# A change to a kernel

A Trainium2 kernel in raw Bass. Each change is traced through the code before it is run; then its result is given, and at the end why.

## The inputs

From the reference program:

~~~python
D_MODEL = 1024
BATCH = 1
SEQ = 256
DEPTH = 1
DEC_BATCH = 8
DEC_SEQ = 1
PAST_LEN = 256
PAGE_SIZE = 128
H_A = 4
DK_A = 128
DV_A = 128
W_A = H_A * DV_A
HGRN_CHUNK = 64
H_B = 4
DK_B = 64
DV_B = 2 * DK_B
QK_B = H_B * 2 * DK_B
W_B = H_B * DV_B
Q_BLOCK = 128
NEG_INF = -1e30
N_EXPERTS = 32
TOP_K = 4
D_FF = D_MODEL
SWIGLU_LIMIT = 7.0
SWIGLU_ALPHA = 1.702
MOE_BLOCK = 128
EPS = 1e-6
IN_SPLITS = (W_A, 2 * W_A, 3 * W_A, 4 * W_A, 4 * W_A + QK_B, 4 * W_A + 2 * QK_B,
             4 * W_A + 2 * QK_B + W_B, 4 * W_A + 2 * QK_B + W_B + D_MODEL)
D_IN = 4 * W_A + 2 * QK_B + W_B + 2 * D_MODEL
kernel_name = 'hgrn2_diffattn_moe_decoder_step'
~~~

The reference program's inputs, by name, type and shape:

~~~text
x_prompt: float32 [1, 256, 1024]
x_sample: float32 [8, 1, 1024]
cache_k: float32 [1, 20, 128, 4, 128]
cache_v: float32 [1, 20, 128, 4, 128]
state_hgrn: float32 [1, 8, 4, 128, 128]
page_table: int32 [8, 2]
c_prompt: float32 [1, 1024]
c_sample: float32 [8, 1024]
w_mod: float32 [1, 1024, 6144]
b_mod: float32 [1, 6144]
g_pre_mix: float32 [1, 1024]
g_post_mix: float32 [1, 1024]
g_pre_ffn: float32 [1, 1024]
g_post_ffn: float32 [1, 1024]
w_in: float32 [1, 1024, 5632]
hgrn_lb: float32 [2, 512]
g_hgrn: float32 [1, 4, 128]
lam_q1: float32 [1, 64]
lam_k1: float32 [1, 64]
lam_q2: float32 [1, 64]
lam_k2: float32 [1, 64]
g_subln: float32 [1, 128]
w_proj_a: float32 [1, 512, 1024]
w_proj_b: float32 [1, 512, 1024]
w_out: float32 [1, 1024, 1024]
w_router: float32 [1, 1024, 32]
b_router: float32 [1, 32]
w_gate_up: float32 [1, 32, 1024, 2048]
b_gate_up: float32 [1, 32, 2048]
w_down: float32 [1, 32, 1024, 1024]
b_down: float32 [1, 32, 1024]
~~~

## The kernel

This version passes the check below. Parts that the changes do not touch are left out, as marked.

~~~python
# ... lines 1 to 3 stand in the diff
import concourse.bass as bass
from concourse import mybir
F32 = mybir.dt.float32
BF16 = mybir.dt.bfloat16
I32 = mybir.dt.int32
U32 = mybir.dt.uint32
ALU = mybir.AluOpType
ACT = mybir.ActivationFunctionType
AX = mybir.AxisListType.X
P = 128
D = 1024
KC = D // P
TP = 256
NS = 8
T = TP + NS
NCH = 3
# ... lines 20 to 27 left out
E = 32
TOPK = 4
M = 32
MAXB = E + T * TOPK // M + 1
LIMIT = 7.0
ALPHA = 1.702
SIG_MAX = 1.0 / (1.0 + math.exp(-ALPHA * LIMIT))
EPS = 1e-6
LAM_INIT = 0.2
# ... lines 37 to 46 stand in the diff
                ("sbias", PAST + 1), ("pair", 32), ("selt", NS), ("maps", 2), ("lamc", 2), ("valid", 2)]
CONST = {}
_at = 0
for _n, _w in CONST_WIDTHS:
    CONST[_n] = (_at, _w)
    _at += _w
NCONST = _at
def constants():
    c = np.zeros((P, NCONST), np.float32)
    def put(name, a):
        at, w = CONST[name]
        c[: a.shape[0], at:at + w] = a
    p = np.arange(P)
    put("ident", np.eye(P))
    put("ones", np.ones((P, P)))
# ... lines 62 to 92 left out
UNITS = [("sc", i) for i in range(4)]
_mods = [("mod", g, k) for g in (1, 2) for k in range(KC)]
MODS_AFTER = 4 * [0] + 4 * [1] + 6 * [2] + 8 * [0]
for _i, _u in enumerate(IN_ORDER):
    for _half in range(2):
        UNITS.append(("in", _u, _half))
        _n = MODS_AFTER[2 * _i + _half]
# ... lines 100 to 103 left out
AUX_ORDER = ["vt"] + [f"xt{k}" for k in range(KC)] + """
# ... lines 105 to 108 left out
AUX_ORDER += "lp sm0 lc sm1 xs rt2 xa0 xa1 l0 rt0 xb0 xb1 l1 rt1".split()
CHUNKS = [2, 0, 1]
AUX = {n: i for i, n in enumerate(AUX_ORDER)}
PROJ_ORDER = [n for u in IN_ORDER for n in IN_NAMES[u]]
PROJ = {n: i for i, n in enumerate(PROJ_ORDER)}
NPROJ = len(PROJ_ORDER)
def build(nc, a, o):
    ctx = ExitStack()
    with ctx:
        def sb(name, shape, dt=F32):
            return ctx.enter_context(nc.sbuf_tensor(name, shape, dt))
        sems = {}
        def S(name):
# ... lines 122 to 128 stand in the diff
        at = 12 * SLOT
        for n, w in (("x", NCH * D), ("gates", 2 * KC * T), ("agT", H * T), ("va", 2 * W), ("vb", 2 * W), ("vas", W),
                     ("vbs", W), ("lamv", 256), ("cT", KC * 32), ("vrows", P), ("VTs", 72), ("VT", P)):
            low[n] = big[:, at:at + w]
            at += w
        assert at <= 9 * UNIT, at
        x = low["x"].rearrange("p (c d) -> p c d", c=NCH)
# ... lines 136 to 141 left out
        lamv = low["lamv"].rearrange("p (i n) -> p i n", i=4)
        cT = low["cT"].rearrange("p (k r) -> p k r", k=KC)
# ... lines 144 to 153 stand in the diff
        tok = sb("tok", [P, W])
        biases = sb("biases", [96, 2 * D], BF16)
        sel = sb("sel", [96, E], BF16)
        zeros = sb("zeros", [96, P], BF16)
        small = sb("small", [P, 672])
        A1 = sb("A1", [P, KC, 9])
        SH1 = sb("SH1", [P, KC, 9])
        A2 = sb("A2", [P, KC, 9])
        SH2 = sb("SH2", [P, KC, 9])
        tab = sb("tab", [1, E + 2], I32)
        used_tab = sb("used_tab", [1, E], I32)
        pgt = sb("pgt", [1, NS * NPG], I32)
# ... lines 166 to 169 left out
        def C(name, rows=P):
            at, w = CONST[name]
# ... lines 172 to 182 left out
        at = base + 4096 + H * T
        KT_ = late[:, at:at + H * T].rearrange("p (h t) -> p h t", h=H)
        ET_rows = late_tile(6, 2 * W).rearrange("p (c n) -> p c n", c=2)
        pa_tile = [late[:, base + 4096:base + 4096 + SLOT].rearrange("p (h n) -> p h n", h=H),
# ... lines 187 to 216 left out
        sh_pieces = late[:, 0:4 * SLOT].rearrange("p (i k n) -> p i k n", i=4, k=2)
# ... lines 218 to 222 left out
        wr = sb("wr", [P, KC, E])
# ... lines 224 to 238 left out
        at = 0
        for n, w in (("ssq", 3), ("rs", 3), ("lb", 12), ("omlb", 4), ("lam", 8), ("egl", 16), ("nm", 16),
                     ("l", 16), ("r", 16), ("snm", 1), ("sl", 1), ("sr", 1), ("top", 24), ("idx", 24),
                     ("idf", 24), ("ge", 12), ("gs", 3), ("gr", 3), ("g", 12), ("grel", 12),
                     ("nb", 32), ("incl", 32), ("cmp", 32), ("first", NCH), ("y2", 6), ("vaT", 32), ("vbT", 32),
                     ("osa", 32), ("osb", 32), ("gsl", 1), ("coef", 1), ("s2", 6), ("rs2", 3), ("lcon", 2 * E)):
            sm[n] = (at, w)
            at += w
        assert at <= 672, at
        def sv(n, lo=0, hi=None, rows=P, r0=0):
            s, w = sm[n]
            return small[r0:rows, s + lo:s + (w if hi is None else hi)]
        mo = {}
# ... lines 252 to 266 stand in the diff
        mask = cst[:, dead + 896:dead + 992].rearrange("p (c e) -> p c e", c=NCH)
        lg = cst[:, dead + 992:dead + 1088].rearrange("p (c e) -> p c e", c=NCH)
        picked = cst[:, dead + 1088:dead + 1472].rearrange("p (c k e) -> p c k e", c=NCH, k=TOPK)
        place = mo["Pm"].rearrange("p (c e) -> p c e", c=NCH)
        mo["eqG"] = cst[:, dead + 1088:dead + 1472]
        mo["Pg"] = cst[:, dead + 512:dead + 608]
        x1_last = modf[:, 0:D]
        squares = cst[:, dead:dead + 512]
        ffn_scale = [(0, 768, attf), (768, D, C("sbias")[:, 0:256])]
# ... lines 276 to 282 stand in the diff
            return tile[32 * j + 32 - NS:32 * j + 32, :].rearrange("t (u w) -> t u w", u=4)
        def own_cols_of(rows, j):
            return rows.rearrange("t (u g w) -> t g u w", u=4, g=4)[:, j]
        def x1_of(c):
            return x1_last if c == 1 else G[:, 1, :]
# ... lines 288 to 305 stand in the diff
            return PB[5 + (AUX[name] + 1) % 3]
        rows_of = [P, P, NS]
        def after_unit(n):
            u = UNITS[n]
            if u[0] == "mod":
# ... lines 311 to 313 left out
            if u[0] == "in" and u[1] == FIRST:
                return "aux_full", AUX["r4"] + 1
# ... lines 316 to 324 left out
        @block.sync
# ... lines 326 to 343 stand in the diff
                             (vrows[VC + 8:VC + 72, :], a["c_sample"].rearrange("a (k p) -> (a k) p", p=P)),
                             (cst[:, 0:P + E], a["consts"][:, 0:P + E])):
                sp.dma_start(dst, src).then_inc(S("small_loaded"), 16)
            sp.dma_start(x[:, 0:2, :], a["x_prompt"][0].rearrange("(c p) d -> p c d", p=P)).then_inc(S("x_loaded"), 16)
            for n, u in enumerate(UNITS):
                if n >= 4:
                    sem, value = after_unit(n - 4)
                    sp.wait_ge(S(sem), value)
# ... lines 352 to 354 left out
                if u[0] == "mod":
                    src = wmod[:, u[2], u[1] * 2048:(u[1] + 1) * 2048]
                elif u[0] == "sc":
                    src = wmod[:, 2 * u[1]:2 * u[1] + 2, D:2 * D]
                    dst = dst.rearrange("p (k n) -> p k n", k=2)
                elif u[0] == "in":
                    src = win[:, :, u[1] * 512 + u[2] * 256:u[1] * 512 + (u[2] + 1) * 256]
                    dst = dst.rearrange("p (k n) -> p k n", k=KC)
                elif u[0] == "pb":
# ... lines 364 to 368 left out
                    dst = dst.rearrange("p (k n) -> p k n", k=2)
# ... lines 370 to 376 stand in the diff
                    load_unit(0)
                    sp.wait_ge(S("out_stored"), 32)
                    sp.wait_ge(S("oa_gated"), 1)
                    load_unit(8)
            sp.wait_ge(S("merge_full"), 2 * KC)
            sp.wait_ge(S("st_stored"), 16)
            for h in range(2):
                sp.wait_ge(S(f"s0_{h}_stored"), 32)
            for n in range(1, 4):
                load_unit(n)
            sp.wait_ge(S("merge_free"), 2 * KC)
            load_unit(7)
            load_unit(6)
            sp.wait_ge(S("wo_half_used"), 1)
            load_unit(4)
            sp.wait_ge(S("yo_full"), 5)
            load_unit(5)
            sp.wait_ge(S("x_spilled"), 16 * 5)
            sp.wait_ge(S("h2_ready"), 2)
# ... lines 396 to 416 stand in the diff
                cols = slice(j * 256, (j + 1) * 256)
                sp.dma_start(x1r[32 * j:32 * j + NS, 2, 0:256], x_spill[TP:T, cols]).then_inc(S("x1_back"), 16)
                sp.dma_start(g2r[32 * j:32 * j + NS, 1, 0:256], g_rows[1, 1:9, cols]).then_inc(S("g2_loaded"), 16)
            for j in range(2):
                sp.wait_ge(S("final_ready"), 3)
                sp.dma_start(o[1][:, 0, j * 256:(j + 1) * 256], outr[32 * j:32 * j + NS, 2, 0:256]
                             ).then_inc(S("samples_stored"), 16)
            sp.wait_ge(S("samples_stored"), 64)
        @block.gpsimd
        def _(pool):
            pool.dma_start(pgt[0:1, :], a["page_table"].rearrange("(a b) n -> a (b n)", a=1)).then_inc(S("pg_loaded"), 16)
            pool.dma_start(mod[0:4, 0, :].rearrange("j (s n) -> j s n", s=2),
# ... lines 429 to 435 stand in the diff
                pool.dma_start(mod[32 * j:32 * j + 9, 1:3, :], src).then_inc(S("bmod_loaded"), 16)
            for i, n in enumerate(("lam_q1", "lam_k1", "lam_q2", "lam_k2")):
                pool.dma_start(lamv[:, i, :], bass.AP(a[n].tensor, 0, [[0, P], [1, 64]])).then_inc(S("lam_loaded"), 16)
            pool.dma_start(bias_f[:, 0:2 * D], a["b_gate_up"][0]).then_inc(S("bias_loaded"), 16)
            for j in range(4):
                g = a["g_post_mix"] if j < 2 else a["g_post_ffn"]
                src = bass.AP(g.tensor, (j % 2) * 512, [[0, 32], [1, 512]])
                pool.dma_start(gpost[32 * j:32 * j + 32, :], src).then_inc(S("gpost_loaded"), 16)
            for j in range(2):
                src = bass.AP(a["g_pre_ffn"].tensor, j * 512, [[0, 32], [1, 512]])
                pool.dma_start(gpre[32 * j:32 * j + 32, :], src).then_inc(S("gpost_loaded"), 16)
            pool.dma_start(wr[:, :, :], a["w_router"][0].rearrange("(k p) e -> p k e", p=P)).then_inc(S("wr_loaded"), 16)
# ... lines 448 to 451 left out
            def pages(b, dst, cache, sem):
                for g in range(NPG):
                    page = pool.value_load(pgt[0:1, b * NPG + g:b * NPG + g + 1], min_val=0,
                                           max_val=a["cache_k"].shape[1] - 1)
# ... lines 456 to 488 left out
            for which, (g, first) in enumerate(((1, 0), (2, 2), (1, 2), (2, 0))):
                for i in range(2):
                    j = first + i
                    pool.dma_start(g_rows[which, :, i * 512:(i + 1) * 512],
                                   mod[32 * j:32 * j + 9, g, :]).then_inc(S("rows_stored"), 16)
# ... lines 494 to 499 left out
            pool.memset(wide[:, 2 * D:3 * D], 0.0).then_inc(S("zeroed"), 1)
# ... lines 501 to 517 left out
            for j in range(4):
                pool.dma_start(own_cols_of(x_spill[TP:T, :], j), own_rows(sx1, j)).then_inc(S("x_spilled"), 16)
            pool.wait_ge(S("x1_half"), 2)
            pool.dma_start(x_spill[0:P, :], x1_of(0)).then_inc(S("x_spilled"), 16)
            pool.wait_ge(S("x1_half"), 4)
            pool.dma_start(x_spill[P:TP, :], x1_last).then_inc(S("last_spilled"), 16)
# ... lines 524 to 531 stand in the diff
                                   ).then_inc(S("bdown_loaded"), 16)
        @block.tensor
        def _(pe):
            def begin(name):
                if AUX[name] >= 3:
                    pe.wait_ge(S("aux_free"), AUX[name] - 2)
                return aux(name)
            def full(mm):
                mm.then_inc(S("aux_full"), 1)
            def unit(*key):
                n = UNIT_AT[key]
                pe.wait_ge(S(f"piece{n % 4}_landed"), 16 * (n // 4 + 1))
# ... lines 544 to 553 left out
            def first_bias(bank, kind):
                pe.wait_ge(S("bmod_loaded"), 16)
                for j in range(4):
                    pe.matmul(bank[32 * j:32 * j + 32, 0:256], ident[0:4, j:j + 1].to_broadcast([4, 32]),
                              mod[0:4, 0, kind * 256:(kind + 1) * 256], start=True, stop=False,
# ... lines 559 to 562 left out
            def first_mods(bank, i, kind):
                if i == 0 and kind == 0:
                    first_bias(bank, kind)
# ... lines 566 to 572 stand in the diff
                        mm = pe.matmul(bank[32 * j:32 * j + 32, 0:256], cT[:, 2 * i + k, :], w[:, k, j * 256:(j + 1) * 256],
                                       start=False, stop=(i == 3 and k == 1))
# ... lines 575 to 581 left out
            def first_cols(name, kind):
                pe.wait_ge(S("mod_free" if kind == 0 else "sc_rows"), 1)
                bank = begin(name)
                for q in range(2):
                    mm = tr(bank[:, q * P:(q + 1) * P], mod[:, 0, kind * 256 + q * P:kind * 256 + (q + 1) * P])
# ... lines 587 to 739 left out
            def outer(pair, b):
                banks = [begin(f"ou{2 * pair + i}{b}") for i in range(2)]
                pe.wait_ge(S("aux_free"), AUX["kks"] + 1)
# ... lines 743 to 767 left out
            def out_b(h):
                bank = begin(f"ob{h}")
                pe.wait_ge(S("aux_free"), AUX[f"pt{h}"] + 1)
# ... lines 771 to 819 left out
            def logit_const_parts():
                bank = begin("lp")
                pe.wait_ge(S("wr_loaded"), 32)
                pe.wait_ge(S("aux_free"), AUX["mt1"] + 1)
# ... lines 824 to 868 left out
            def branch(name, src, first):
                for s in range(KC):
                    if first + s == 2:
                        head_sums("a", ETf)
# ... lines 873 to 879 stand in the diff
                        pe.wait_ge(S("merge_free"), i - 3)
# ... lines 881 to 888 left out
            branch("pa", OA, KC)
# ... lines 890 to 912 left out
            def samples_T():
                bank = begin("xs")
                pe.wait_ge(S("h2_ready"), 1)
# ... lines 916 to 918 left out
            def sample_logits():
# ... lines 920 to 922 left out
                for q in range(2):
                    for j in range(4):
                        at = (4 * q + j) * E
# ... lines 926 to 975 left out
            cols = [GU[:, c * E:(c + 1) * E] for c in range(NCH)]
# ... lines 977 to 982 left out
                pe.matmul(cols[c], C("ones", 32), mask[0:32, 2, :], start=True, stop=False, tile_position=(0, 0))
# ... lines 984 to 991 left out
            pe.matmul(sums, C("ones", 32), mask[0:32, 2, :], start=True, stop=False, tile_position=(0, 0))
# ... lines 993 to 995 left out
            pe.matmul(cols[1], C("tri"), mask[:, 1, :], start=False, stop=True).then_inc(S("counts_full"), 1)
            pe.matmul(sums, C("ones"), mask[:, 1, :], start=False, stop=True).then_inc(S("counts_full"), 1)
            def down_biases():
                pe.wait_ge(S("bdown_loaded"), 16 * 8)
                pe.wait_ge(S("gate_T_ready"), 1)
                for c in range(2):
                    for half in range(2):
                        for j in range(4):
                            rows = slice(32 * j, 32 * j + 32)
                            pe.matmul(acc(c, half)[rows, :], gate_T[rows, c * E:(c + 1) * E], b_down[half][rows, :],
                                      start=False, stop=False, tile_position=(32 * j, 32 * j))
                for j in range(4):
                    rows = slice(32 * j, 32 * j + 32)
# ... lines 1009 to 1011 left out
            def groups(row):
                return row.rearrange("p (t u h j c) -> p t j h u c", t=2, u=2, h=2, j=2)
            def gather():
# ... lines 1015 to 1019 left out
                for j in range(4):
                    rows = slice(32 * j, 32 * j + 32)
# ... lines 1022 to 1025 left out
            def scatter_prompt(last, chunks=(0, 1)):
                for c in chunks:
                    for half in range(2):
                        rows = slice(64 * half + 32 * c, 64 * half + 32 * c + 32)
# ... lines 1030 to 1032 left out
            def scatter_samples(last):
                for j in range(4):
                    rows = slice(32 * j, 32 * j + 32)
                    mm = pe.matmul(ACC2[32 * j:32 * j + NS, 0:256], mo["PgT"][rows, TP:T],
                                   mo["y"][rows, (j % 2) * 256:(j % 2 + 1) * 256], start=False, stop=last,
                                   tile_position=(32 * j, 32 * j))
                mm.then_inc(S("scattered"), 1)
            def gates_T():
                for c in range(2):
                    for j in range(4):
                        pe.matmul(GU[32 * j:32 * j + 32, c * P:(c + 1) * P], mo["Pg"][:, c * M:(c + 1) * M],
                                  ident, start=True, stop=True, tile_position=(0, 32 * j))
                for j in range(4):
                    mm = pe.matmul(GU[32 * j:32 * j + 32, TP:T], mo["Pg"][0:32, 2 * M:3 * M], C("selt", 32),
                                   start=True, stop=True, tile_position=(0, 32 * j))
                mm.then_inc(S("gates_turned"), 1)
            def gate_up(e, b):
                    pe.wait_ge(S("xT_ready"), b + 1)
                    pe.wait_ge(S("pgT_ready"), b + 1)
# ... lines 1052 to 1065 stand in the diff
                    pe.wait_ge(S("y_ready"), b + 1)
                    gather()
                    scatter_prompt(False)
                    scatter_samples(False)
                    pe.wait_ge(S("pg_ready"), b + 1)
                    pe.wait_ge(S("gu_free"), b + 1)
# ... lines 1072 to 1092 stand in the diff
            pe.wait_ge(S("h2_ready"), NCH)
            gather()
            pe.wait_ge(S("aux_free"), AUX["rt1"] + 1)
# ... lines 1096 to 1119 left out
            for j in range(4):
                rows = slice(64 * (j // 2), 64 * (j // 2) + 64)
# ... lines 1122 to 1125 left out
            for c in range(2):
                for half in range(2):
                    rows = slice(64 * half, 64 * half + 64)
# ... lines 1129 to 1136 left out
        def _(act):
# ... lines 1138 to 1162 left out
            for k in range(KC):
                act.wait_ge(S("aux_full"), AUX[f"xt{k}"] + 1)
                act.wait_ge(S("aux_free"), AUX[f"xt{k}"])
# ... lines 1166 to 1175 left out
            def prompt_exp(h, m):
                i = 2 * h + m
                act.wait_ge(S("s_ready"), i + 1)
                for q, (lo, hi) in enumerate(((0, P), (P, 3 * P))):
# ... lines 1180 to 1182 left out
            def take_rows(name, dst):
                for c in range(2):
                    do(act.activation(dst[:, c, :], bank(f"{name}{c}")[:, :], ACT.Copy), "proj_free")
                if name == "va":
                    act.wait_ge(S("aux_full"), AUX["vbT"] + 1)
                do(act.activation(tok[:, :], bank(f"{name}s")[:, :], ACT.Copy), "proj_free")
# ... lines 1189 to 1195 stand in the diff
            act.wait_ge(S("lam_dots"), 1)
            do(act.activation(sv("lam", 2, 4), sv("lam", 0, 2), ACT.Exp), "lam_exp")
# ... lines 1198 to 1235 left out
            act.wait_ge(S("aux_free"), AUX["ob3"] + 1)
# ... lines 1237 to 1249 left out
            act.wait_ge(S("aux_free"), AUX["na0"])
            for i in range(3):
                act.wait_ge(S("aux_full"), AUX[f"na{i}"] + 1)
# ... lines 1253 to 1260 left out
            def x1_square(c, i):
                act.wait_ge(S("x1_half"), 2 * c + i + 1)
                cols = slice(i * 512, (i + 1) * 512)
                do(act.activation(squares[:, :], x1_of(c)[:, cols], ACT.Square,
                                  accum_out=sv("s2", 2 * c + i, 2 * c + i + 1)), "squares_ready")
            def sum_root(name, c, at):
                act.wait_ge(S("squares_summed"), at)
                do(act.activation(sv(name, c, c + 1), sv(name, c, c + 1), ACT.Sqrt, scale=1.0 / D,
                                  bias=eps[:, :]), "roots_ready")
            def group_root(name, bank):
                act.wait_ge(S("aux_full"), AUX[bank] + 1)
                act.wait_ge(S("aux_free"), AUX[bank])
                do(act.activation(sv(name, 2, 3), aux(bank)[:, 0:1], ACT.Sqrt, scale=1.0 / D, bias=eps[:, :]), "samples_act")
                act.nop().then_inc(S("aux_free"), 1)
            def x1T_copy(c, i, name):
                act.wait_ge(S("aux_full"), AUX[name] + 1)
                act.wait_ge(S("aux_free"), AUX[name])
# ... lines 1278 to 1280 left out
            def parts_copy(c):
                act.wait_ge(S("aux_full"), AUX[f"l{c}"] + 1)
                act.wait_ge(S("aux_free"), AUX[f"l{c}"])
# ... lines 1284 to 1287 left out
            act.wait_ge(S("aux_full"), AUX["lp"] + 1)
            act.wait_ge(S("aux_free"), AUX["lp"])
# ... lines 1290 to 1297 left out
            act.wait_ge(S("aux_full"), AUX["xs"] + 1)
# ... lines 1299 to 1316 left out
            x1T_copy(1, 1, "xb1")
            parts_copy(1)
            act.wait_ge(S("P_ready"), 1)
            do(act.activation(places.rearrange("p c e -> p (c e)"), GU[:, 0:NCH * E], ACT.Copy), "samples_act")
            for step, c in enumerate(CHUNKS):
# ... lines 1322 to 1336 stand in the diff
            act.wait_ge(S("scattered"), nblocks + 1)
            do(act.activation(out_sq[:, 0:256], ACC2[:, 0:256], ACT.Square, accum_out=sv("y2", 4, 5)), "m2_ready")
            for c in range(2):
                act.wait_ge(S("scattered"), nblocks + 2 + c)
                for half in range(2):
                    if half:
                        act.wait_ge(S("gain_read"), 2 * c + 2)
                    do(act.activation(out_sq, acc(c, half), ACT.Square,
                                      accum_out=sv("y2", 2 * c + half, 2 * c + half + 1)), "m2_ready")
            def root(c):
                act.wait_ge(S("m2_summed"), c + 1)
                do(act.activation(sv("rs", c, c + 1), sv("ssq", c, c + 1), ACT.Sqrt, scale=1.0 / D,
# ... lines 1349 to 1367 left out
        def _(dve):
# ... lines 1369 to 1373 left out
            def bank(name):
                dve.wait_ge(S("aux_full"), AUX[name] + 1)
                return aux(name)
            def ts(out, in_, s1, s2, op0, op1=None, sem="dve_link"):
                do(dve.tensor_scalar(out, in_, s1, s2, op0, op1) if op1 is not None
                   else dve.tensor_scalar(out, in_, s1, None, op0), sem)
# ... lines 1380 to 1441 left out
            dve.wait_ge(S("aux_free"), AUX["mt0"])
            free()
            tt(hT[:, :, TP:T], hT[:, :, TP:T], A1[:, :, 1:9], ALU.mult)
            for k in range(KC):
                ts(hT[:, k, 0:TP], hT[:, k, 0:TP], A1[:, k, 0:1], None, ALU.mult, sem="hT_ready")
# ... lines 1447 to 1461 left out
            for k in range(KC):
                ts(hT[:, k, 0:TP], hT[:, k, 0:TP], SH1[:, k, 0:1], None, ALU.add, sem="hT_ready")
# ... lines 1464 to 1478 left out
            for i in range(2):
                cols = slice(i * D, (i + 1) * D)
# ... lines 1481 to 1497 left out
            def biased(h, m):
                i = 2 * h + m
                b = bank(f"sc{h}{m}")
                at, _w = CONST["bias"]
# ... lines 1502 to 1507 left out
            def difference(h):
# ... lines 1509 to 1512 left out
                for q, (lo, hi) in enumerate(((0, P), (P, 3 * P))):
                    r0, r1 = sv("r", 4 * h + q, 4 * h + q + 1), sv("r", 4 * h + 2 + q, 4 * h + 3 + q)
# ... lines 1515 to 1640 left out
            def head_sum(branch, msf):
                for i in range(3):
                    cols = slice(i * 352, (i + 1) * 352)
# ... lines 1644 to 1710 left out
            def y_gain(c, i):
                dve.wait_ge(S("squares_ready"), 4 * c + i + 1)
                dve.wait_ge(S("g1_loaded"), 48)
                cols = slice(i * 512, (i + 1) * 512)
# ... lines 1715 to 1719 left out
            def residual(c):
                dve.wait_ge(S("roots_ready"), 2 * c + 1)
                do(dve.reciprocal(sv("rs", c, c + 1), sv("rs", c, c + 1)))
                for i in range(2):
                    cols = slice(i * 512, (i + 1) * 512)
# ... lines 1725 to 1737 left out
            def h2_rows(c):
                for lo, hi, row in ffn_shift:
                    stt(xn[:, c, lo:hi], xn[:, c, lo:hi], sv("rs2", c, c + 1), row, ALU.mult, ALU.add)
                dve.nop().then_inc(S("h2_ready"), 1)
            def read_logits(c):
                stt(lg[:, c, :], bank(f"rt{c}")[:, 0:E], sv("rs2", c, c + 1), sv("lcon", 0, E), ALU.mult, ALU.add)
                dve.wait_ge(S("aux_free"), AUX[f"rt{c}"])
# ... lines 1745 to 1756 left out
            def top_less(c):
                ts(sv("gr", c, c + 1), sv("top", 8 * c, 8 * c + 1), -1.0, None, ALU.mult, sem="top_ready")
# ... lines 1759 to 1767 left out
            dve.wait_ge(S("aux_free"), AUX["lc"])
# ... lines 1769 to 1808 left out
            pos = GU[:, 0:NCH * E].rearrange("p (c e) -> p c e", c=NCH)
# ... lines 1810 to 1812 left out
            do(dve.scalar_tensor_tensor(P3, C("iota_slot").unsqueeze(1).to_broadcast([P, NCH, M]), 1.0,
                                        sv("first").unsqueeze(2).to_broadcast([P, NCH, M]), ALU.add, ALU.is_equal), "P_ready")
            over = mo["eq"][:, 0:9 * E].rearrange("p (e s) -> p e s", e=E)
            dve.wait_ge(S("counts_full"), 2)
            tt(over, DN[:, 0:E].unsqueeze(2).to_broadcast([P, E, 9]),
               C("steps").unsqueeze(1).to_broadcast([P, E, 9]), ALU.is_gt)
            do(dve.tensor_reduce(sv("nb"), over, AX, ALU.add))
            do(dve.tensor_tensor_scan(sv("incl"), C("ones")[:, 0:E], sv("nb"), 0.0, ALU.mult, ALU.add))
            do(dve.memset(tab[0:1, :], 0))
            dve.wait_ge(S("gathered"), 1)
# ... lines 1823 to 1829 stand in the diff
            do(dve.memset(mo["y"], 0.0), "y_ready")
            dve.nop().then_inc(S("gates_turned"), 1)
            tt(sv("cmp"), sv("incl"), sv("nb"), ALU.subtract)
            dve.wait_ge(S("samples_act"), 7)
            stt(place, sv("cmp").unsqueeze(1).to_broadcast([P, NCH, E]), float(M), places, ALU.mult, ALU.add)
            tt(picked, onehot, place.unsqueeze(2).to_broadcast([P, NCH, TOPK, E]), ALU.mult)
            do(dve.tensor_reduce(sv("grel"), picked.rearrange("p c k e -> p (c k) e"), AX, ALU.add))
            ts(sv("grel", 2 * TOPK, 3 * TOPK), sv("grel", 2 * TOPK, 3 * TOPK), C("valid")[:, 1:2], None, ALU.add)
            do(dve.tensor_tensor(eq3, iota, g3, ALU.is_equal))
            for step, c in enumerate(CHUNKS):
                dve.wait_ge(S("ge_ready"), step + 1)
                do(dve.reciprocal(sv("gs", c, c + 1), sv("gs", c, c + 1)))
                ts(sv("ge", 4 * c, 4 * c + 4), sv("ge", 4 * c, 4 * c + 4), sv("gs", c, c + 1), None, ALU.mult)
                pick = picked[:, c, :, :]
                tt(pick, onehot[:, c, :, :], sv("ge", 4 * c, 4 * c + 4).unsqueeze(2).to_broadcast([P, TOPK, E]), ALU.mult)
# ... lines 1845 to 1851 stand in the diff
                dve.tensor_tensor(eqG3, eq3, ge3, ALU.mult).then_inc(S("eqG_ready"), 1)
                dve.tensor_scalar(sv("grel"), sv("grel"), float(-M), None, ALU.add).then_inc(S("grel_moved"), 1)
# ... lines 1854 to 1857 left out
                dve.wait_ge(S("gathered"), b + 1)
# ... lines 1859 to 1880 stand in the diff
                expert_block(b)
                dve.wait_ge(S("y_copied"), b + 1)
                for j in range(4):
                    rows, other = slice(32 * j, 32 * j + 32), slice(32 * (j ^ 1), 32 * (j ^ 1) + 32)
                    mm = dve.tensor_tensor(mo["y"][rows, :], DN[rows, :], mo["y_part"][other, :], ALU.add)
# ... lines 1886 to 1889 left out
            def gained(c, half):
                cols = slice(half * 512, (half + 1) * 512)
                tt(outr[:, c, cols], acc(c, half), g2r[:, 0, cols], ALU.mult, "gain_read")
# ... lines 1893 to 1934 left out
~~~

## The check

Each version is built for the chip and then run in the instruction-level simulator with its race detector on. The run must end, and the outputs must be finite and agree with the reference within bounds. A version can fail by a data race, a semaphore race, a deadlock, NaN or inf, wrong values, a read of memory that it has not written, or a refusal by the build. The simulator fills memory that was never written with NaN and refuses most reads of bytes that still belong to an earlier tile.

## Change 1, to the kernel above

~~~diff
--- before.py
+++ after.py
@@ -1,3 +1,4 @@
+import collections
 import math
 from contextlib import ExitStack
 import numpy as np
@@ -37,10 +38,26 @@
 NEG = -1e30
 SLOT = 2048
 UNIT = 4096
-NSLOT = 10
+HALF = 2048
+NHALF = 21
+NFIRST = 10
 NU = 6
 NLOAD = E * NU
-LAST_ROWS = [(0, 2), (2, 3), (3, 4)]
+def half_place(m):
+    return (m + 1) % NHALF
+def in_halves(n):
+    return n >= NFIRST and (n % NU == 4 or half_place(2 * n + 1) == 0 or n == NLOAD - 1)
+HALF_LANDED = {}
+_count = collections.Counter({"part0_landed": 2, "part1_landed": 2, "part2_landed": 1})
+for _n in range(NLOAD):
+    _count[f"w{_n % NFIRST}_landed"] += 1
+    HALF_LANDED[2 * _n] = (f"w{_n % NFIRST}_landed", 16 * _count[f"w{_n % NFIRST}_landed"])
+    HALF_LANDED[2 * _n + 1] = HALF_LANDED[2 * _n]
+    if in_halves(_n) and _n < NLOAD - 1:
+        _name = f"part{_count['halves'] % 3}_landed"
+        _count["halves"] += 1
+        _count[_name] += 1
+        HALF_LANDED[2 * _n + 1] = (_name, 16 * _count[_name])
 D_IN = 5632
 CONST_WIDTHS = [("ident", 128), ("onehot_e", E), ("ones", 128), ("tri", 128), ("iota_slot", M), ("iota_e", E),
                 ("steps", 9), ("slot", 1), ("causal", 128), ("bias", H * 384), ("scan", T),
@@ -122,7 +139,11 @@
             if name not in sems:
                 sems[name] = ctx.enter_context(nc.semaphore(name))
             return sems[name]
-        big = sb("big", [P, (NSLOT - 1) * UNIT])
+        halves = sb("halves", [P, NHALF * HALF + KC * T + 2 * D - UNIT])
+        mod = halves[:, 0:1536].rearrange("p (g n) -> p g n", g=3)
+        gpost = halves[:, 1536:HALF]
+        big = halves[:, HALF:HALF + (NFIRST - 1) * UNIT]
+        hTG = halves[:, (NHALF - 2) * HALF:]
         late = big[:, 0:8 * SLOT]
         ring = big[:, 8 * SLOT:12 * SLOT]
         low = {}
@@ -144,10 +165,7 @@
         vrows, VTs, VT = low["vrows"], low["VTs"], low["VT"]
         cst = sb("cst", [P, NCONST])
         wide = sb("wide", [P, NCH * D])
-        hTG = sb("hTG", [P, KC * T + 2 * D])
         hT = hTG[:, 0:KC * T].rearrange("p (k t) -> p k t", k=KC)
-        mod = sb("mod", [P, 3, 512])
-        gpost = sb("gpost", [P, 512])
         gpre = sb("gpre", [P, 512])
         G = hTG[:, KC * T:KC * T + 2 * D].rearrange("p (s n) -> p s n", s=2)
         att_even = sb("att", [P, 2, 384])
@@ -252,15 +270,17 @@
         modf = mod[:, :, :].rearrange("p g n -> p (g n)")
         attf = att_even[:, :, :].rearrange("p m n -> p (m n)")
         dead, _w = CONST["bias"]
-        mo["glu"], mo["lin"], mo["sig"] = (modf[0:64, i * 512:(i + 1) * 512] for i in range(3))
-        act_rows = modf[:, 2 * 512:2 * 512 + 256]
+        at, w = CONST["ones"]
+        mo["lin"] = cst[:, at:at + 256]
+        mo["sig"] = wide[:, 2 * D + 256:2 * D + 512]
         mo["y"] = tok[:, :]
         mo["y_part"] = cst[:, CONST["scan"][0] - 64:CONST["scan"][0] + 448]
         mo["eq"] = attf[:, 0:NCH * TOPK * M]
         mo["Pm"] = attf[:, 384:384 + NCH * M]
         mo["PgT"] = attf[:, 480:480 + T]
-        b_down = [modf[:, 0:512], gpost[:, :]]
-        gate_T = wr[:, :, :].rearrange("p k e -> p (k e)")[:, 0:NCH * E]
+        b_down = [gpre[:, :], wide[:, 2 * D + 512:3 * D]]
+        gate_T, places = (wr[:, :, :].rearrange("p k e -> p (k e)")[:, i * NCH * E:(i + 1) * NCH * E] for i in range(2))
+        places = places.rearrange("p (c e) -> p c e", c=NCH)
         mo["xT"] = cst[:, dead:dead + 256]
         mo["actT"] = cst[:, dead + 256:dead + 512]
         onehot = cst[:, dead + 512:dead + 896].rearrange("p (c k e) -> p c k e", c=NCH, k=TOPK)
@@ -276,7 +296,6 @@
         ffn_shift = [(0, 512, tok[:, :]), (512, D, gpost[:, :])]
         sh2, sx1, sgain, sscale = (wide[:, 2 * D + 256 * i:2 * D + 256 * (i + 1)] for i in range(4))
         lparts = wide[:, 2 * D + 512:2 * D + 768].rearrange("p (c t) -> p c t", c=2)
-        places = wide[:, 2 * D + 768:2 * D + 768 + NCH * E].rearrange("p (c e) -> p c e", c=NCH)
         sshift, h2sT = modf[:, 1024:1280], modf[:, 1280:1536]
         wr_s = gpre[:, 0:KC * E]
         def own_rows(tile, j):
@@ -288,18 +307,19 @@
         x1r = big[:, 3 * UNIT:3 * UNIT + NCH * D].rearrange("p (c d) -> p c d", c=NCH)
         g2r = big[:, 4 * UNIT:4 * UNIT + 2 * D].rearrange("p (s d) -> p s d", s=2)
         outr = big[:, 5 * UNIT:5 * UNIT + NCH * D].rearrange("p (c d) -> p c d", c=NCH)
-        out_sq = big[:, 2 * UNIT:2 * UNIT + 512]
+        out_sq = big[:, 6 * UNIT:6 * UNIT + 512]
         acc_of = {(0, 0): PB[0], (0, 1): PB[1], (1, 0): PB[2], (1, 1): PB[3]}
         GU = PB[4]
         DN, MISC, ACC2 = (PB[5 + ((AUX["rt1"] + 2) + i) % 3] for i in range(3))
         def acc(c, half):
             return acc_of[c, half][:, :]
-        def unit_slot(n):
-            if n % NSLOT == NSLOT - 1:
-                return hTG[:, 0:UNIT]
-            return big[:, (n % NSLOT) * UNIT:(n % NSLOT + 1) * UNIT]
-        def unit_landed(n):
-            return S(f"w{n % NSLOT}_landed"), 16 * (n // NSLOT + 1)
+        def half_tile(m):
+            return halves[:, half_place(m) * HALF:(half_place(m) + 1) * HALF]
+        def unit_tile(n):
+            return halves[:, half_place(2 * n) * HALF:half_place(2 * n) * HALF + UNIT]
+        def half_landed(m):
+            name, value = HALF_LANDED[m]
+            return S(name), value
         def slot(i):
             return ring[:, i * SLOT:(i + 1) * SLOT]
         def aux(name):
@@ -326,18 +346,21 @@
         def _(sp):
             wmod = a["w_mod"][0].rearrange("(k p) n -> p k n", p=P)
             win = a["w_in"][0].rearrange("(k p) n -> p k n", p=P)
-            def load_unit(n):
+            def unit_of(n):
                 e, u = n // NU, n % NU
                 if u < 4:
-                    src = a["w_gate_up"][0, e, u * 2 * P:(u + 1) * 2 * P, :].rearrange("(p r) n -> p (r n)", r=2)
-                else:
-                    src = a["w_down"][0, e, (u - 4) * 4 * P:(u - 3) * 4 * P, :].rearrange("(p r) n -> p (r n)", r=4)
-                sp.dma_start(unit_slot(n), src).then_inc(unit_landed(n)[0], 16)
+                    return a["w_gate_up"][0, e, u * 2 * P:(u + 1) * 2 * P, :].rearrange("(p r) n -> p (r n)", r=2)
+                return a["w_down"][0, e, (u - 4) * 4 * P:(u - 3) * 4 * P, :].rearrange("(p r) n -> p (r n)", r=4)
+            def load_unit(n):
+                sp.dma_start(unit_tile(n), unit_of(n)).then_inc(half_landed(2 * n)[0], 16)
+            def load_half(m):
+                cols = slice((m % 2) * HALF, (m % 2 + 1) * HALF)
+                sp.dma_start(half_tile(m), unit_of(m // 2)[:, cols]).then_inc(half_landed(m)[0], 16)
             def load_pa():
                 w = a["w_proj_a"][0].rearrange("(h p) n -> p h n", p=P)
                 sp.wait_ge(S("self_ready"), 1)
                 sp.wait_ge(S("pd_ready"), H)
-                sp.dma_start(pa_tile[0], w[:, :, 0:512]).then_inc(S("pa0_landed"), 16)
+                sp.dma_start(pa_tile[0], w[:, :, 0:512]).then_inc(S("part2_landed"), 16)
                 sp.wait_ge(S("ms_ready"), 1)
                 sp.dma_start(pa_tile[1], w[:, :, 512:1024]).then_inc(S("pa1_landed"), 16)
             for dst, src in ((vrows[VC:VC + 8, :], a["c_prompt"].rearrange("a (k p) -> (a k) p", p=P)),
@@ -370,7 +393,7 @@
                 sp.dma_start(dst, src).then_inc(S(f"piece{n % 4}_landed"), 16)
                 if u == ("in", FIRST, 1):
                     for i in range(4):
-                        sp.dma_start(sh_pieces[:, i, :, :], wmod[:, 2 * i:2 * i + 2, 0:D]).then_inc(S(f"sh{i // 2}_landed"), 16)
+                        sp.dma_start(sh_pieces[:, i, :, :], wmod[:, 2 * i:2 * i + 2, 0:D]).then_inc(S(f"part{i // 2}_landed"), 16)
                 if u == ("wo", 1):
                     sp.wait_ge(S("s0_ready"), H)
                     sp.wait_ge(S("oF_ready"), 1)
@@ -396,21 +419,30 @@
             sp.wait_ge(S("x1_half"), 4)
             sp.wait_ge(S("aux_full"), AUX["l1"] + 1)
             load_unit(9)
+            sp.wait_ge(S("last_spilled"), 16)
+            sp.wait_ge(S("h2_ready"), NCH)
+            load_half(2 * NFIRST)
             sp.wait_ge(S("tab_ready"), 1)
-            for n in range(NSLOT, NLOAD):
-                e, u = (n - NSLOT) // NU, (n - NSLOT) % NU
-                if n == NSLOT or u == 0:
-                    before = sp.value_load(used_tab[0:1, e:e + 1], min_val=0, max_val=NU * MAXB)
-                sp.wait_ge(S("w_used"), before + (u + 1))
-                if n < NLOAD - 1:
-                    load_unit(n)
-                else:
-                    src = a["w_down"][0, E - 1, 4 * P:8 * P, :].rearrange("(p r) n -> p (r n)", r=4)
-                    for i, (r0, r1) in enumerate(LAST_ROWS):
-                        cols = slice(r0 * D, r1 * D)
-                        sp.dma_start(unit_slot(n)[:, cols], src[:, cols]).then_inc(S(f"piece{i}_landed"), 16)
-            before = sp.value_load(used_tab[0:1, E - 2:E - 1], min_val=0, max_val=NU * MAXB)
-            sp.wait_ge(S("w_used"), before + NU)
+            user = -1
+            for n in range(NFIRST, NLOAD):
+                for m in range(2 * n, 2 * n + 2):
+                    if m < NHALF or (m % 2 == 0 and not in_halves(n)):
+                        continue
+                    e, h = (m - NHALF) // (2 * NU), (m - NHALF) % (2 * NU)
+                    if e != user:
+                        user = e
+                        before = sp.value_load(used_tab[0:1, e:e + 1], min_val=0, max_val=2 * NU * MAXB)
+                    sp.wait_ge(S("w_used"), before + (h + 1))
+                    if not in_halves(n):
+                        load_unit(n)
+                    elif m < 2 * NLOAD - 1:
+                        load_half(m)
+                    else:
+                        for i in range(2):
+                            sp.dma_start(half_tile(m)[:, i * D:(i + 1) * D], unit_of(n)[:, (2 + i) * D:(3 + i) * D]
+                                         ).then_inc(S(f"piece{i}_landed"), 16)
+            before = sp.value_load(used_tab[0:1, E - 2:E - 1], min_val=0, max_val=2 * NU * MAXB)
+            sp.wait_ge(S("w_used"), before + 2 * NU)
             sp.dma_start(x1r[:, 0:2, :], x_spill[0:TP, :].rearrange("(c p) d -> p c d", p=P)).then_inc(S("x1_back"), 16)
             sp.dma_start(g2r[:, 0, :], bass.AP(g_rows.tensor, 9 * D, [[0, P], [1, D]])).then_inc(S("g2_loaded"), 16)
             for j in range(4):
@@ -429,7 +461,7 @@
                            bass.AP(a["b_mod"].tensor, 0, [[256, 4], [D, 2], [1, 256]])).then_inc(S("bmod_loaded"), 16)
             pool.memset(mod[:, 1:3, :], 0.0).then_inc(S("zeroed"), 1)
             pool.wait_ge(S("hT_ready"), KC)
-            pool.wait_ge(S("sh1_landed"), 32)
+            pool.wait_ge(S("part1_landed"), 32)
             pool.wait_ge(S("zeroed"), 1)
             for j in range(4):
                 src = bass.AP(a["b_mod"].tensor, 2048 + j * 512, [[0, 9], [2048, 2], [1, 512]])
@@ -524,8 +556,7 @@
             pool.wait_ge(S("cst_loaded"), 16)
             pool.tensor_copy(sel[:, :], C("onehot_e", 96)).then_inc(S("sel_ready"), 1)
             pool.wait_ge(S("h2_ready"), NCH)
-            pool.wait_ge(S("aux_full"), AUX["xb1"] + 1)
-            pool.wait_ge(S("last_spilled"), 16)
+            pool.wait_ge(S("aux_full"), AUX["rt1"] + 1)
             for j in range(4):
                 for half in range(2):
                     pool.dma_start(b_down[half][32 * j:32 * j + 32, :], a["b_down"][0, :, half * 512:(half + 1) * 512]
@@ -566,7 +597,7 @@
                 if kind:
                     w = unit("sc", i).rearrange("p (k n) -> p k n", k=2)
                 else:
-                    pe.wait_ge(S(f"sh{i // 2}_landed"), 32)
+                    pe.wait_ge(S(f"part{i // 2}_landed"), 32)
                     w = sh_pieces[:, i, :, :]
                 for k in range(2):
                     for j in range(4):
@@ -873,7 +904,7 @@
                     if name == "pb":
                         w = unit(name, s // 4).rearrange("p (h n) -> p h n", h=H)
                     else:
-                        pe.wait_ge(S(f"pa{s // 4}_landed"), 16)
+                        pe.wait_ge(S("part2_landed" if s < 4 else "pa1_landed"), 16)
                         w = pa_tile[s // 4]
                     i = first + s
                     if i >= 4:
@@ -1052,14 +1083,12 @@
                     for j in range(4):
                         pe.matmul(GU[32 * j:32 * j + 32, :], sel[:, e:e + 1].to_broadcast([96, M]), groups(biases[:, :])[:, j // 2, j % 2],
                                   start=True, stop=False)
-                    for u in range(4):
-                        pe.wait_ge(*unit_landed(e * NU + u))
-                        w = unit_slot(e * NU + u)
-                        for r in range(2):
-                            for j in range(4):
-                                mm = pe.matmul(GU[32 * j:32 * j + 32, :], mo["xT"][:, (2 * u + r) * M:(2 * u + r + 1) * M],
-                                               groups(w[:, r * 2 * D:(r + 1) * 2 * D])[:, j // 2, j % 2],
-                                               start=False, stop=(u == 3 and r == 1))
+                    for k in range(8):
+                        m = 2 * NU * e + k
+                        pe.wait_ge(*half_landed(m))
+                        for j in range(4):
+                            mm = pe.matmul(GU[32 * j:32 * j + 32, :], mo["xT"][:, k * M:(k + 1) * M],
+                                           groups(half_tile(m))[:, j // 2, j % 2], start=False, stop=(k == 7))
                         mm.then_inc(S("w_used"), 1)
             def rest(e, b):
                     pe.wait_ge(S("P_ready"), b + 2)
@@ -1072,21 +1101,19 @@
                     pe.wait_ge(S("sig_ready"), b + 1)
                     gates_T()
                     pe.wait_ge(S("actT_ready"), b + 1)
-                    for u in range(2):
-                        in_pieces = e * NU + 4 + u == NLOAD - 1
+                    for k in range(4):
+                        m = 2 * NU * e + 8 + k
+                        in_pieces = m == 2 * NLOAD - 1
                         if not in_pieces:
-                            pe.wait_ge(*unit_landed(e * NU + 4 + u))
-                        w = unit_slot(e * NU + 4 + u)
-                        for r in range(4):
+                            pe.wait_ge(*half_landed(m))
+                        for r in range(2):
                             if in_pieces:
-                                for i, (r0, _r1) in enumerate(LAST_ROWS):
-                                    if r == r0:
-                                        pe.wait_ge(S(f"piece{i}_landed"), 16 * (len(UNITS[i::4]) + 1))
+                                pe.wait_ge(S(f"piece{r}_landed"), 16 * (len(UNITS[r::4]) + 1))
                             for half in range(2):
-                                j = 2 * half + r % 2
-                                mm = pe.matmul(DN[32 * j:32 * j + 32, :], mo["actT"][:, (4 * u + r) * M:(4 * u + r + 1) * M],
-                                               w[:, r * D + half * 512:r * D + (half + 1) * 512],
-                                               start=(u == 0 and r < 2), stop=(u == 1 and r >= 2))
+                                j = 2 * half + r
+                                mm = pe.matmul(DN[32 * j:32 * j + 32, :], mo["actT"][:, (2 * k + r) * M:(2 * k + r + 1) * M],
+                                               half_tile(m)[:, r * D + half * 512:r * D + (half + 1) * 512],
+                                               start=(k == 0), stop=(k == 3))
                         mm.then_inc(S("w_used"), 1)
             add_zeros(2)
             pe.wait_ge(S("P_ready"), 1)
@@ -1189,7 +1216,7 @@
             for j in range(H):
                 take(QT, "bq", j, scale=0.125)
                 if j == 1:
-                    act.wait_ge(S("sh1_landed"), 32)
+                    act.wait_ge(S("part1_landed"), 32)
                     act.dma_start(cst[:, P + E:], a["consts"][:, P + E:]).then_inc(S("cst_loaded"), 16)
             for j in range(H):
                 take(KT_, "bk", j)
@@ -1322,15 +1349,18 @@
                 act.wait_ge(S("top_ready"), step + 1)
                 do(act.activation(sv("ge", 4 * c, 4 * c + 4), sv("top", 8 * c, 8 * c + 4), ACT.Exp,
                                   bias=sv("gr", c, c + 1), accum_out=sv("gs", c, c + 1)), "ge_ready")
-            act.wait_ge(S("last_spilled"), 16)
+            act.wait_ge(S("x_spilled"), 16 * 5)
             act.wait_ge(S("tab_ready"), 1)
             nblocks = act.value_load(tab[0:1, E:E + 1], min_val=1, max_val=MAXB)
             with act.Fori(0, nblocks) as b:
-                act.wait_ge(S("w_used"), b * NU + 4)
-                act.activation(mo["sig"], GU[0:64, :], ACT.Sigmoid, scale=ALPHA).then_inc(S("sig_ready"), 1)
+                act.wait_ge(S("w_used"), b * 2 * NU + 8)
+                for h in range(2):
+                    sig = act.activation(mo["sig"][64 * h:64 * h + 64, :], GU[0:64, h * 256:(h + 1) * 256], ACT.Sigmoid,
+                                         scale=ALPHA)
+                sig.then_inc(S("sig_ready"), 1)
                 act.wait_ge(S("gates_turned"), b + 2)
                 act.activation(mo["PgT"], GU[:, 0:T], ACT.Copy).then_inc(S("pgT_ready"), 1)
-                act.wait_ge(S("w_used"), b * NU + NU)
+                act.wait_ge(S("w_used"), b * 2 * NU + 2 * NU)
                 act.wait_ge(S("y_ready"), b + 1)
                 act.activation(mo["y_part"], DN[:, :], ACT.Copy).then_inc(S("y_copied"), 1)
             do(act.activation(sv("sl"), eps[:, :], ACT.Sqrt))
@@ -1823,7 +1853,7 @@
             dve.transpose(mo["xT"], MISC[:, 0:256]).then_inc(S("xT_ready"), 1)
             copy(tab[0:1, 1:E + 1], sv("incl", rows=1))
             ts(tab[0:1, E + 1:E + 2], sv("incl", E - 1, E, rows=1), -1.0, None, ALU.add)
-            ts(used_tab[0:1, :], sv("incl", rows=1), -1.0, float(NU), ALU.add, ALU.mult)
+            ts(used_tab[0:1, :], sv("incl", rows=1), -1.0, float(2 * NU), ALU.add, ALU.mult)
             dve.nop().then_inc(S("tab_ready"), 1)
             top_less(0)
             top_less(1)
@@ -1845,7 +1875,6 @@
                 do(dve.tensor_reduce(lg[:, c, :], pick.rearrange("p k e -> p e k"), AX, ALU.add))
             do(dve.transpose(gate_T, lg.rearrange("p c e -> p (c e)")))
             dve.nop().then_inc(S("gate_T_ready"), 1)
-            dve.wait_ge(S("last_spilled"), 16)
             nblocks = dve.value_load(tab[0:1, E:E + 1], min_val=1, max_val=MAXB)
             before_last = dve.value_load(tab[0:1, E + 1:E + 2], min_val=1, max_val=MAXB)
             def expert_block(b):
@@ -1859,22 +1888,24 @@
                 dve.tensor_reduce(P3, eq_sum, AX, ALU.add).then_inc(S("P_ready"), 1)
                 dve.wait_ge(S("gates_turned"), b + 1)
                 dve.tensor_reduce(Pg3, eqG_sum, AX, ALU.add).then_inc(S("pg_ready"), 1)
-                dve.wait_ge(S("w_used"), b * NU + 4)
-                dve.tensor_scalar(mo["lin"], GU[64:128, :], 1.0 + LIMIT, 1.0 - LIMIT, ALU.min, ALU.max
-                                  ).then_inc(S("lin_ready"), 1)
+                dve.wait_ge(S("w_used"), b * 2 * NU + 8)
+                for h in range(2):
+                    lin = dve.tensor_scalar(mo["lin"][64 * h:64 * h + 64, :], GU[64:128, h * 256:(h + 1) * 256],
+                                            1.0 + LIMIT, 1.0 - LIMIT, ALU.min, ALU.max)
+                lin.then_inc(S("lin_ready"), 1)
                 dve.wait_ge(S("lin_ready"), b + 1)
                 dve.wait_ge(S("sig_ready"), b + 1)
-                dve.scalar_tensor_tensor(mo["lin"], GU[0:64, :], LIMIT, mo["lin"], ALU.min, ALU.mult
-                                         ).then_inc(S("gu_free"), 1)
+                for h in range(2):
+                    rows = slice(64 * h, 64 * h + 64)
+                    lin = dve.scalar_tensor_tensor(mo["lin"][rows, :], GU[0:64, h * 256:(h + 1) * 256], LIMIT,
+                                                   mo["lin"][rows, :], ALU.min, ALU.mult)
+                lin.then_inc(S("gu_free"), 1)
                 dve.wait_ge(S("gu_free"), b + 1)
-                for h in range(2):
-                    cols = slice(h * 256, (h + 1) * 256)
-                    mm = dve.scalar_tensor_tensor(act_rows[64 * h:64 * h + 64, :], mo["sig"][:, cols], SIG_MAX,
-                                                  mo["lin"][:, cols], ALU.min, ALU.mult)
-                mm.then_inc(S("act_ready"), 1)
+                dve.scalar_tensor_tensor(mo["lin"], mo["sig"], SIG_MAX, mo["lin"], ALU.min, ALU.mult
+                                         ).then_inc(S("act_ready"), 1)
                 dve.wait_ge(S("act_ready"), b + 1)
                 dve.transpose(mo["actT"].rearrange("p (k m) -> p k m", m=M),
-                              act_rows.rearrange("p (u i r) -> p u r i", u=2, r=4)).then_inc(S("actT_ready"), 1)
+                              mo["lin"].rearrange("p (u i r) -> p u r i", u=2, r=4)).then_inc(S("actT_ready"), 1)
                 dve.wait_ge(S("gathered"), b + 2)
                 dve.transpose(mo["xT"], MISC[:, 0:256]).then_inc(S("xT_ready"), 1)
             with dve.Fori(0, before_last) as b:
~~~

### Trace

1. The hunks in order.
   - Header: adds `collections`. `NSLOT` and `LAST_ROWS` give way to `HALF`, `NHALF=21`, `NFIRST=10`, `half_place`, `in_halves` and the `HALF_LANDED` table.
   - `sb("big")`, `hTG`, `mod` and `gpost` become views of one tensor, `halves`.
   - `mo["lin"]` moves to `ones`/`tri`. `mo["sig"]` moves to `wide[2D+256:2D+512]`. `b_down` moves to `gpre` and `wide[2D+512:3D]`, and `places` to `wr`.
   - `out_sq` moves to `6*UNIT`. `half_tile`, `unit_tile` and `half_landed` are new.
   - SP: `load_half` is new; `pa0_landed` and `sh*_landed` become `part*_landed`; an early `load_half(20)` is added; the refill loop runs by halves.
   - Pool: waits change before `b_down`. PE: `w_used` is counted per half. ACT and DVE: `w_used` targets double and `sig`/`lin` become 128-row tiles. `used_tab` is scaled by 12.

2. Does the space still fit? Before, in floats per partition: 36864 (`big`) + 4160 (`hTG`) + 1536 + 512 = 43072. After: 21\*2048 + 2112 + 2048 - 4096 = 43072. Equal, so there is no growth.

3. Do the views land correctly? Place 0 is `halves[0:2048]`, holding `mod` and `gpost`. `big` is `[2048:38912]`. `hTG` starts at 19\*2048 = 38912 and is 4160 long. Half 0 takes place 1, unit 9 (halves 18 and 19) takes places 19 and 20, and half 20 takes place 0. A unit whose two halves straddle 20 and 0 is caught by `half_place(2*n+1) == 0`. The geometry is sound.

4. Is reuse of the bytes ordered? Half m replaces half m-21.
   - First trip: n=10, m=21, e=0, h=0 waits `before + 1`, so half 0 has been used.
   - Middle: n=11 is not in halves, m=22 is skipped, and m=23 waits for half 2, which follows half 1, before loading places 2 and 3.
   - Last: m=383 gives 362 = 30\*12+2, so e=30, h=2.
   - `used_tab` is (incl-1)\*12 and PE increments once per half, 8 in `gate_up` and 4 in `rest`. The counts agree.

5. Does `load_half(20)` overwrite live `mod` or `gpost` bytes? `x1_last` is stored before `last_spilled` 16. The PE reads for chunk 1 end before `l1`, which `aux_full` already covered. `ffn_shift` reads `gpost` before `h2_ready` reaches 3. These waits stand in front of the load, so the data are safe.

6. The new homes.
   - `lin` over `ones`/`tri` is written after `w_used` 8; PE's count matmuls and DVE's own scan come earlier.
   - `sig` over `sx1` is behind `x_spilled` 80.
   - `b_down` is behind `aux_full` of `rt1`, after the PE reads of `wr_s` and `lparts`.
   - `places` is written after `parts_copy(1)`, so the logits' use of `wr` is past.
   - Whether late left-out lines read `ones` again is not printed.

7. Arithmetic in the block: `sig` and `lin` rows 64h hold columns h\*256 of `GU`, the layout that `act_rows` had. The new operands have one PSUM input and at most one SBUF tensor input each, with 4-byte dtypes. `sig` is rewritten only after the next block's 8 halves, which follow `actT_ready`. This is closed.

8. The end of the loop: expert 31's halves 372..383 lie in places 16..20 and 0..6, that is, floats below 14336 or from 32768 up. `x1r` starts at 12288+2048 = 14336, `g2r` at 18432, `outr` at 22528 and `out_sq` at 26624. None overlaps, and expert 30 is waited for.

9. Now the landing semaphores. `_count[f"w{_n % NFIRST}_landed"] += 1` gives unit 0 the pair (`w0_landed`, 16), used for halves 0 and 1. Unit 10 gives half 20 the pair (`w0_landed`, 32) and half 21 the pair (`part0_landed`, 48). Initial counts 2, 2 and 1 match the two `sh` DMAs on each of part0 and part1 and one `pa` DMA on part2. Values agree with the increments.

10. Question: when `load_half(20)` adds 16 to `w0_landed`, is unit 0's own 16 known to have arrived? Unit 0 is issued in the `("wo", 1)` branch, and its only waiter is PE's `pe.wait_ge(*half_landed(m))` for m=0 and 1, at `w0_landed >= 16`. In front of `load_half(2 * NFIRST)` SP waits on `last_spilled` and `h2_ready`, and earlier on `x1_half` and `aux_full`. None follows from `w0_landed`. The old loop waited `before + (0 + 1)` on `w_used` before loading unit 10, so PE had already passed unit 0's wait. That order is gone.

11. Does issue on one SP queue order the two transfers? The Trainium skill's DMA page says that completion is not FIFO per issuing engine, and that with two DMAs in flight on one semaphore the later one's early engine completions can fill the count for the earlier. If nothing else orders the two, `w0_landed >= 16` can be met by part of unit 0 plus part of half 20, and PE may then read half 0 before it has landed.

12. Is it only the first case? n=16 has 16%6 = 4, so it goes in halves. `load_half(32)` waits for half 11's use, which is unit 5's second half, and increments `w6_landed`. Unit 6's wait, half 12, comes after half 11 in PE order and has not been shown to pass. The distance is 21 halves while the names repeat after 20, so every first half loaded alone runs one half ahead of its semaphore's previous wait. Units loaded whole wait for half 2n-20, the first half of unit n-10, so those are ordered.

13. Does another wait close it? All former waits on `w*_landed` went through `unit_landed`, whose uses the diff removes, and the new ones go through `half_landed` on PE. No other printed wait is on `w0_landed`.

14. Weighing: space, bytes, counts and arithmetic hold, and no cycle of waits appeared. What remains is the increment by a first half loaded alone, such as half 20's of `w0_landed`, unordered with PE's previous wait on that semaphore. Values would likely come out right in simulated time, since unit 0 was issued long before, but the race detector examines exactly this. The forecast is a semaphore race.

Verdict before the run: it fails with a semaphore race (chance of passing: 20 in 100).

### Result

The version failed with a semaphore race.

~~~text
SemaphoreRace: PE (I-3604) waits for semaphore $119 w0_landed >= 32, which can be met by SP (I-184) (incremented it to 32) and also by SP (I-251) (incremented it to 48): on hardware the wait may pass after either.
~~~

## Trying a fix

Step 12 found it: I-184 matches half 20, PE's wait at 32, and I-251 half 40, to 48. Half 40 awaits the use of half 19 only. Repair: order every lone first half after its semaphore's previous landing; `load_half` covers all, step 10's case included.

~~~diff
--- before.py
+++ after.py
@@ -355,4 +355,6 @@
                 sp.dma_start(unit_tile(n), unit_of(n)).then_inc(half_landed(2 * n)[0], 16)
             def load_half(m):
+                if m % 2 == 0:
+                    sp.wait_ge(*half_landed(m - 2 * NFIRST))
                 cols = slice((m % 2) * HALF, (m % 2 + 1) * HALF)
                 sp.dma_start(half_tile(m), unit_of(m // 2)[:, cols]).then_inc(half_landed(m)[0], 16)
~~~

Half 40 now issues only after SP sees `w0_landed >= 32`, so its increment follows the one that PE's wait counts. Half 20 likewise follows unit 0's 16. The awaited load was always issued earlier on SP, so no cycle arises. Counts and space stay unchanged. Second halves reuse a `part` name at least 24 halves later, beyond the 21 needed. A hidden fault in left-out lines, such as a late read of `ones`, remains the main risk. Chance of passing: 77 in 100.

The patched version passed the check.

The run confirms that `sp.wait_ge(*half_landed(m - 2 * NFIRST))` in `load_half` clears the check; the patched version was not run on a chip. The patch cures the fault and keeps the change's loads by halves. It gives up one overlap: a lone first half, and the SP loads behind it, cannot issue until the half 20 places earlier has landed. The pair of step 10 was never reported.

## Why change 1 failed

An increment that a wait does not count is safe if it is ordered after that wait, or after the increments that the wait counted. Before the change, tiles and names both came round after `NSLOT` units, so `before + (u + 1)` on `w_used` gave that order. The Trainium skill's DMA page says that two DMAs in flight on one semaphore can fill each other's count, so a chip could read a half before it has landed; not run.

The trace in hindsight. Step 12 decided it. Steps 10, 11 and 14 worked the pair unit 0 and half 20, at 16; the message names the pair half 20 and half 40, at 32. The result leaves the earlier pair unreported; the wait in the patched version stands before both loads.

Step 7 is false: "at most one SBUF tensor input each". `dve.scalar_tensor_tensor(mo["lin"], mo["sig"], SIG_MAX, mo["lin"], ...)` has two, both from partition 0, and no PSUM input, so "one PSUM input" is false of it as well. Step 6 rested on left-out lines for the old users of `ones` and `wr`; the patched version's pass supports it in the simulator. Step 14's "would likely come out right" is a guess, not run.

To carry over. When a ring's refill granularity changes, compare the reuse distance of the landing semaphores with that of the tiles: the next load on a semaphore must be ordered after the consumer's previous wait on it, or after the landing which that wait counts; the wait that frees the tile may give neither.
